# A change to a kernel

A Trainium2 kernel in Tile. Each change is traced through the code before it is run; then its result is given, and at the end why.

## The inputs

From the reference program:

~~~python
D_MODEL = 1024
BATCH = 1
SEQ = 512
DEPTH = 1
HEAD_DIM = 64
N_ATTN_HEADS = 8
ATTN_WIDTH = N_ATTN_HEADS * HEAD_DIM
N_SGU_GROUPS = 8
SGU_GROUP_DIM = 64
SGU_WIDTH = N_SGU_GROUPS * SGU_GROUP_DIM
MIX_WIDTH = ATTN_WIDTH + SGU_WIDTH
IN_WIDTH = 3 * ATTN_WIDTH + 2 * SGU_WIDTH
DILATION_PATTERNS = ((128, 1), (512, 4), (2048, 16))
SGU_CHUNK = 128
ROPE_THETA = 500000.0
ROT_DIM = HEAD_DIM // 4
N_GROUPS = 4
EXPERTS_PER_GROUP = 8
TOP_K = 2
EXPERT_FF = 256
LN_EPS = 1e-5
NEG_INF = -1e30
DEEPNORM_ALPHA = (2 * DEPTH) ** 0.25
DEEPNORM_BETA = (8 * DEPTH) ** -0.25
DEPTH_2 = 2
GRID_W = 64
NA_HEADS = D_MODEL // (4 * HEAD_DIM)
NA_WIN_H = 8
NA_WIN_W = 16
MLA_HEADS = 3 * D_MODEL // (8 * HEAD_DIM)
MLA_Q_LORA = D_MODEL // 4
MLA_KV_LORA = D_MODEL // 8
MLA_NOPE = 64
MLA_ROPE = 32
MLA_V = 64
MLA_BLOCK = 128
SWA_HEADS = 3 * D_MODEL // (8 * HEAD_DIM)
SWA_KV_HEADS = 2
SWA_WINDOW = 128
SWA_BLOCK = 128
ROPE_THETA_2 = 10000.0
N_EXPERTS = 16
EC_CAPACITY = 2
def setup_inputs(seed=0):
    out = dict(first_inputs(seed))
    for name, value in second_inputs(seed + 1).items():
        if name != "x":
            out[name + "_2"] = value
    return out
def setup_inputs(seed=0):
    import zlib
    import numpy as np
    out = dict(_drawn_inputs(seed))
    spreads = {}
    factors = {'sgu_ln_b': 6.145,
     'b_group': 6.335,
     'b_expert': 6.827,
     'mla_q_norm_2': 3.256,
     'swa_sink_2': 8.0}
    for name, (base, spread) in spreads.items():
        noise = np.random.default_rng([zlib.crc32(name.encode()), seed]).standard_normal(out[name].shape)
        drawn = base * np.exp(spread * noise) if base else spread * noise
        out[name] = __import__('jax').numpy.asarray(drawn.astype(out[name].dtype))
    for name, factor in factors.items():
        out[name] = (out[name] * factor).astype(out[name].dtype)
    return out
~~~

## The kernel

This version passes the check below. Parts that the changes do not touch are left out, as marked.

~~~python
import math
import numpy as np
import concourse.bacc as _bacc
import concourse.bass as bass
import concourse.tile as _tile
from concourse import mybir
from concourse.bass_utils import run_bass_kernel_spmd as _run
import concourse._compat as _compat
def _quiet(msg, *args, **kwargs):
    kwargs.pop("level", None)
_compat.warn_once_per_call_stack = _quiet
_compat.log.warn_once_per_call_stack = _quiet
# ... lines 13 to 16 left out
F = mybir.dt.float32
R = mybir.dt.float32r
# ... lines 19 to 22 left out
OP = mybir.AluOpType
AX = mybir.AxisListType
P = 128
NT = 4
D = 1024
NEG = -1e30
# ... lines 29 to 35 stand in the diff
PI_A = 6.28125
PI_B = 0.0019350051879882812
PI_C = float(np.float32(TWO_PI - PI_A - PI_B))
MAGIC = 12582912.0
# ... lines 40 to 52 left out
def _constants():
    c = {}
    i = np.arange(P)
    eye = np.eye(P, dtype=np.float32)
    x = np.arange(512)
    d = i[:, None] + 384 - x[None, :]
    mult = (d <= 128).astype(int) + (d % 4 == 0) + (d % 16 == 0)
    with np.errstate(divide="ignore"):
        mix = np.where((d >= 0) & (mult > 0), -np.log(np.maximum(mult, 1e-30)), -NEG).astype(np.float32)
# ... lines 62 to 71 stand in the diff
    parts = [("eye", eye), ("ones", ones), ("before", before), ("tok", tok), ("num", num), ("mix", mix), ("tril", tril),
             ("inv1", inv1), ("iota", iota), ("band", band)]
    for name, dim in (("64", 64), ("32", 32)):
        inv = (1.0 / (np.float32(10000.0) ** (np.arange(0, dim, 2, dtype=np.float32) / np.float32(dim)))).astype(np.float32)
        ang = (np.arange(512, dtype=np.float32)[:, None] * inv[None, :]).astype(np.float32)
        for f, g in (("cos", np.cos), ("sin", np.sin)):
            t = g(ang.astype(np.float64)).astype(np.float32).reshape(NT, P, dim // 2).transpose(1, 0, 2)
            parts.append((f + name, t.reshape(P, -1)))
        if dim == 32:
            both = ang.T[np.r_[0:16, 0:16]].astype(np.float64)
            turn = np.concatenate([np.ones((64, 512)), np.cos(both), np.sin(both) * np.repeat([[-1.0], [1.0]], 16, 0)])
            parts.append(("turn", (turn * -(96.0 ** -0.5)).astype(np.float32)))
    at = 0
    for name, a in parts:
        c[name] = (at, a.shape[1])
        at += a.shape[1]
    return c, np.ascontiguousarray(np.concatenate([a for _, a in parts], 1), dtype=np.float32)
CONST, CONST_ARRAY = _constants()
NA_TILES = [[(0, 128, 0)], [(192, 128, 128)], [(384, 128, 256)], [(128, 64, 0), (320, 64, 256)]]
def _window_bias(rpb):
    out = np.full((rpb.shape[0], P, 4, 4, 256), NEG, rpb.dtype)
    for i, pieces in enumerate(NA_TILES):
        at = 0
        for q0, n, k0 in pieces:
            q, k = np.arange(q0, q0 + n), np.arange(k0, k0 + 256)
# ... lines 97 to 100 left out
            out[:, at:at + n, :, i] = np.where(inside, rpb[:, :, dr, dc], rpb.dtype.type(NEG)).transpose(0, 2, 1, 3)
            at += n
    return out
def _layout(inp):
    a = {k: np.asarray(v) for k, v in inp.items()}
    out = {}
    def rows(w, per):
        return w.reshape(w.shape[0] // P, P, -1) if per is None else w
# ... lines 109 to 158 left out
class Rows:
    def __init__(self, tiles):
        self.tiles = tiles
    def __getitem__(self, at):
        p, t, *rest = at
        return self.tiles[t // 2][(p, t % 2, *rest)]
class Kernel:
# ... lines 166 to 169 left out
    def copy(self, out, in_, eng=None):
        nc = self.nc
        if eng is None:
# ... lines 173 to 180 left out
    def constants(self, pool, first, last, eng=None, bufs=None):
        a, (b, n) = CONST[first][0], CONST[last]
        t = pool.tile([P, b + n - a], F, name="cst", **({} if bufs is None else {"bufs": bufs}))
        (eng or self.nc.gpsimd).dma_start(t, self.I["const"][:, a:b + n])
        for name, (at, n) in CONST.items():
            if a <= at <= b:
                setattr(self, name, t[:, at - a:at - a + n])
    def quarter(self, i, shape, name):
        return self.wide.tile(shape, R, name=name, tag=f"w{i}")
# ... lines 190 to 192 left out
    def half(self, i, kind, n, side=None):
        return self.places.tile([P, n, 2048 // n], kind, name="half", tag=f"{side or self.free}{i}")
    def rows(self, side):
        return Rows([self.half(i, F, 2, side) for i in range(2)])
    def bcast_row(self, dst, name, lead=None, eng=None):
        src = self.I[name]
        if lead is not None:
# ... lines 200 to 202 left out
    def rsqrt(self, y, x, scale, eps):
# ... lines 204 to 207 left out
        nc.vector.tensor_scalar(a, x, scale, eps, op0=OP.mult, op1=OP.add)
        nc.vector.tensor_scalar(y.bitcast(I32), a.bitcast(I32), 1, None, op0=OP.logical_shift_right)
        nc.vector.tensor_scalar(y.bitcast(I32), y.bitcast(I32), -1.0, 1597463007.0, op0=OP.mult, op1=OP.add)
        nc.vector.tensor_scalar(a, a, -0.5, None, op0=OP.mult)
        for _ in range(3):
            nc.vector.tensor_tensor(t, y, y, OP.mult)
            nc.vector.tensor_tensor(t, t, a, OP.mult)
            nc.vector.scalar_tensor_tensor(y, t, 1.5, y, op0=OP.add, op1=OP.mult)
# ... lines 216 to 221 left out
    def unit(self, src, shape):
        k = self.ring_at
        self.ring_at += 1
        if k in self.once:
            t = self.once[k]()
        else:
            pool, tag = self.ring[(k - sum(x < k for x in self.once)) % len(self.ring)]
# ... lines 229 to 233 left out
    def split(self, pool, w, tag, bufs=None, scale=None):
        nc = self.nc
        kw = {} if bufs is None else {"bufs": bufs}
        t = pool.tile([P, 2] + list(w.shape[1:]), R, name=tag, tag=tag, **kw)
# ... lines 238 to 240 left out
    def transpose_split(self, src, hi, lo, gain=None, bias=None, tmp=None):
        nc = self.nc
        for j in range(8):
# ... lines 244 to 246 left out
            if gain is None:
                nc.scalar.activation(hi(j), ps, AF.Copy)
                nc.vector.tensor_tensor(lo(j), ps, hi(j), OP.subtract)
            elif bias is None:
# ... lines 251 to 253 left out
            else:
                g, b = gain[:, j:j + 1], bias[:, j:j + 1]
                x = tmp[0].tile([P, 512], F, name="p", tag="p", bufs=tmp[1])
                nc.vector.tensor_scalar(x, ps, g, b, op0=OP.mult, op1=OP.add)
                nc.scalar.activation(hi(j), x, AF.Copy)
                nc.vector.tensor_tensor(lo(j), x, hi(j), OP.subtract)
    def project(self, ws_pool, xT, unit, width, evac, tag="A"):
        acc = [self.psum.tile([P, 2, 256], F, name="acc", tag=tag, bufs=2 if tag == "A" else self.nS)
               for _ in range(2)]
        for jj in range(4):
            ws = self.split(ws_pool, unit[:, 2 * jj:2 * jj + 2, :], "ws")
            for j in range(2):
                k = 2 * jj + j
                for t in range(NT):
                    self.mm3(acc[t // 2][:, t % 2, :width],
                             (xT[0](k)[:, t * P:(t + 1) * P], xT[1](k)[:, t * P:(t + 1) * P]),
                             (ws[:, 0, j], ws[:, 1, j]),
# ... lines 271 to 275 left out
        ps = self.psum.tile([P, 512], F, name="pT", tag="T", bufs=2)
# ... lines 277 to 284 left out
        ps = self.psum.tile([P, 512], F, name="pT", tag="T", bufs=2)
        for t in range(NT):
            nc.tensor.transpose(ps[:, t * P:(t + 1) * P], src(t), self.eye)
        ps = order(ps)
        nc.scalar.activation(k1, ps, AF.Copy)
        nc.vector.tensor_tensor(k2, ps, k1, OP.subtract)
    def soft(self, work, pairs, keys, mask=None, sink=None, neg=True, pieces=((0, P, 0),)):
# ... lines 292 to 300 left out
        if mask is None:
            nc.vector.tensor_reduce(st[:, 0:1], s[:, :n], axis=AX.X, op=OP.min)
            src = s[:, :n]
        else:
            for a, b, k0 in pieces:
                nc.vector.tensor_tensor_reduce(p[a:b, :n], s[a:b, k0:k0 + n], mask[a:b], 1.0,
                                               (3e38 if neg else -3e38) if sink is None else sink[1],
                                               OP.add, OP.min if neg else OP.max, st[a:b, 0:1])
# ... lines 309 to 313 left out
        if sink is not None:
            nc.scalar.activation(st[:, 2:3], st[:, 0:1], AF.Exp, bias=sink[0])
            nc.vector.tensor_tensor(st[:, 1:2], st[:, 1:2], st[:, 2:3], OP.add)
# ... lines 317 to 325 left out
    def pv(self, o, pts, vs, at=0, m=P):
        n = len(vs[0])
        for b in range(n):
            for s in range(2):
                self.nc.tensor.matmul(o[64 * s:64 * s + 64], vs[s][b], pts[s][:, b * P + at:b * P + at + m],
                                      start=(b == 0), stop=(b == n - 1))
    def slots_of(self, pool, sel, n):
        nc = self.nc
        ps = self.psum.tile([P, 512], F, name="pS", tag="S", bufs=self.nS)
        for t in range(NT):
            for u in range(t + 1):
                nc.tensor.matmul(ps[:, t * n:(t + 1) * n], self.ones_b if u < t else self.before_b, sel[:, u],
                                 start=(u == 0), stop=(u == t))
        return ps[:, :NT * n].rearrange("p (t e) -> p t e", t=NT)
    def combine(self, pool, y, tok, h, by_half=False, old=None, bufs=1, both=False):
        nc = self.nc
# ... lines 342 to 348 stand in the diff
            order.sort(key=lambda x: x[1])
        for at, (t, n) in enumerate(order):
            tag = "OS"[at % 2] if both else "O"
            ps = self.psum.tile([P, 512], F, name="pO", tag=tag, bufs=self.nO)
            k = 0
            for q in range(len(ds)):
                for i in range(2):
                    nc.tensor.matmul(ps, ds[q][:, t * P:(t + 1) * P], y[q][i][:, n * 512:(n + 1) * 512],
                                     start=(k == 0), stop=(k == 2 * len(ds) - 1))
                    k += 1
            hs = h[:, t, n * 512:(n + 1) * 512]
            nc.vector.tensor_tensor(hs, ps, (old or h)[:, t, n * 512:(n + 1) * 512], OP.add)
# ... lines 361 to 364 left out
    def run(self, out, stop=None):
        nc, tc, I = self.nc, self.tc, self.I
        self.once, self.ring_at = {}, 0
        from contextlib import ExitStack
        with ExitStack() as es:
            perm = es.enter_context(tc.tile_pool(name="perm", bufs=1))
            self.places = es.enter_context(tc.tile_pool(name="places", bufs=1, reuse_waits="tile"))
# ... lines 372 to 374 left out
            self.mid = es.enter_context(tc.tile_pool(name="mid", bufs=2, reuse_waits="tile"))
# ... lines 376 to 379 left out
            self.h, self.free = h, _ = self.rows("a"), "b"
            self.constants(perm, "eye", "num", nc.scalar)
            for t in range(NT):
# ... lines 383 to 389 stand in the diff
                nc.gpsimd.dma_start(self.cols[:, l], I["cols2"][l])
            self.slot = perm.tile([P, NT, 32], F, name="slot")
            self.gate = perm.tile([P, NT, 32], F, name="gate")
# ... lines 393 to 412 left out
    def attention1(self):
        nc, tc, I, h = self.nc, self.tc, self.I, self.h
        from contextlib import ExitStack
        with ExitStack() as es:
            self.banks(es, 3, 1)
            self.bp = (5, 6)
            big = es.enter_context(tc.tile_pool(name="a1x", bufs=1, reuse_waits="tile"))
            ws = self.mid
            heads = tc.alloc_tile_pool(name="a1k", bufs=2, side="right", reuse_waits="tile")
            self.constants(big, "mix", "inv1")
# ... lines 423 to 429 left out
            nc.vector.tensor_tensor(ang, posf.unsqueeze(2).to_broadcast([P, NT, 8]),
                                    self.inv1[:, None, :].to_broadcast([P, NT, 8]), OP.mult)
            turns = big.tile([P, NT, 8], F, name="turns")
            nc.vector.tensor_scalar(turns, ang, 1.0 / TWO_PI, MAGIC, op0=OP.mult, op1=OP.add)
            nc.vector.tensor_scalar(turns, turns, MAGIC, None, op0=OP.subtract)
            for c in (PI_A, PI_B, PI_C):
                nc.vector.scalar_tensor_tensor(ang, turns, -c, ang, op0=OP.mult, op1=OP.add)
# ... lines 437 to 439 left out
            half = big.tile([P, NT, 8], F, name="half")
            nc.scalar.activation(sn[:, :, 1], ang, AF.Sin)
            nc.scalar.activation(half, ang, AF.Sin, scale=0.5)
            nc.vector.tensor_scalar(sn[:, :, 0], sn[:, :, 1], -1.0, None, op0=OP.mult)
            nc.vector.tensor_tensor(half, half, half, OP.mult)
            nc.vector.tensor_scalar(half, half, -2.0, 1.0, op0=OP.mult, op1=OP.add)
            for i in range(2):
                nc.vector.tensor_copy(cs[:, :, i], half)
            mix = [self.half(i, R, 4) for i in range(2)]
            q, k, v = [None] * 2, [None] * 2, [None] * 2
            u, vs = [pool.tile([P, NT, 512], F, name="uv", tag=tag, bufs=1) for pool, tag in self.v]
            def rotate(dst, t, n):
                x = dst[:, :, 0:16].rearrange("p n (s e) -> p n s e", s=2)
                a = heads.tile([P, n, 2, 8], F, name="ra", tag=f"ra{n}")
                for s in range(2):
                    nc.vector.tensor_tensor(a[:, :, s], x[:, :, 1 - s],
                                            sn[:, t, s][:, None, :].to_broadcast([P, n, 8]), OP.mult)
                nc.vector.tensor_tensor(x, x, cs[:, t][:, None].to_broadcast([P, n, 2, 8]), OP.mult)
                nc.vector.tensor_tensor(x, x, a, OP.add)
# ... lines 459 to 464 left out
            def evac_k(g):
                k[g] = heads.tile([P, NT, 4, 2, 64], F, name="k")
                def f(t, ps):
                    nc.scalar.activation(k[g][:, t], ps.rearrange("p (h e) -> p h e", h=4).unsqueeze(2)
                                         .to_broadcast([P, 4, 2, 64]), AF.Copy)
# ... lines 470 to 476 left out
            def evac_gelu(dst, half):
                def f(t, ps):
                    nc.scalar.activation(dst[:, t, half * 256:(half + 1) * 256], ps, AF.Gelu)
                return f
            def attend(g):
                for pr in range(2):
                    qs = [heads.tile([P, 512], R, name="qs", tag="qs", bufs=4) for _ in range(2)]
                    ks = [[heads.tile([P, 512], R, name="ks", tag="ks", bufs=8) for _ in range(2)] for _ in range(2)]
# ... lines 485 to 501 left out
            def proj(c, evac):
                w = self.unit(I["w1"][c], [P, 8, 256])
                self.project(ws, xT, w, 256, evac)
            def out(half, mx, then=lambda n: None):
                wo = [self.unit(I["wo1"][2 * half + b], [P, 2, D]) for b in range(2)]
                for n in range(4):
                    acc = [self.psum.tile([P, 2, 256], F, name="acc", tag="A", bufs=2) for _ in range(2)]
                    for b in range(2):
                        w = self.split(ws, wo[b][:, :, n * 256:(n + 1) * 256], "ws")
# ... lines 511 to 517 left out
                    for t in range(NT):
                        hs = h[:, t, n * 256:(n + 1) * 256]
                        nc.vector.scalar_tensor_tensor(hs, hs, 1.0 if half else ALPHA, acc[t // 2][:, t % 2],
                                                       op0=OP.mult, op1=OP.add)
# ... lines 522 to 532 left out
            self.ring = self.spots(self.more, N_RING2[0])
# ... lines 534 to 542 left out
            for g in range(0, 8, 4):
# ... lines 544 to 546 left out
                nc.vector.tensor_tensor(wst[:, g:g + 4], ps, self.tril[:, None, :].to_broadcast([P, 4, P]), OP.mult)
# ... lines 548 to 552 left out
            for t in range(NT):
                nc.vector.scalar_tensor_tensor(vs[:, t], vs[:, t], vm[:, t:t + 1], gb[0], op0=OP.subtract, op1=OP.mult)
                nc.vector.scalar_tensor_tensor(vs[:, t], vs[:, t], vr[:, t:t + 1], gb[1], op0=OP.mult, op1=OP.add)
            for g in range(8):
# ... lines 557 to 559 left out
                nc.vector.scalar_tensor_tensor(ug, ps, bsp[:, g:g + 1], ug, op0=OP.add, op1=OP.mult)
# ... lines 561 to 569 left out
            then = next(router)
            out(0, mix)
            out(1, smix, then)
            next(router, None)
    def router1(self):
        nc, tc, I, h = self.nc, self.tc, self.I, self.h
        slot, gate, cnt = self.slot, self.gate, self.cnt
        rt = tc.alloc_tile_pool(name="m1x", bufs=1, side="right", reuse_waits="tile")
# ... lines 578 to 584 left out
        nc.vector.tensor_tensor(wg, wr, lnc[:, 0].unsqueeze(2).to_broadcast([P, 8, 36]), OP.mult)
        wgs = self.split(rt, wg, "wgs")
        nc.vector.tensor_tensor(wr, wr, lnc[:, 1].unsqueeze(2).to_broadcast([P, 8, 36]), OP.mult)
        csum = rt.tile([P, 2, 36], F, name="csum")
        for i, w in enumerate((wg, wr)):
# ... lines 590 to 596 stand in the diff
                nc.vector.tensor_tensor(csum[:, 1], pb[:, :36], br, OP.add)
        lg = rt.tile([P, NT, 40], F, name="lg")
        nc.vector.memset(lg, -3e38)
        st = rt.tile([P, NT, 2, 6], F, name="lst")
        pl = self.psum.tile([P, 512], F, name="pS", tag="S", bufs=self.nS)
        def part(n):
            xh, xl = [rt.tile([P, 2, 512], R, name=m, tag=m, bufs=2) for m in ("rxh", "rxl")]
            for i in range(2):
# ... lines 605 to 608 left out
                nc.scalar.activation(xh[:, i], ps, AF.Copy)
                nc.vector.tensor_tensor(xl[:, i], ps, xh[:, i], OP.subtract)
                self.mm3(pl[:36], (wgs[:, 0, j], wgs[:, 1, j]), (xh[:, i], xl[:, i]), start=(j == 0), stop=(j == 7))
# ... lines 612 to 620 left out
        nc.vector.tensor_tensor(cor, csum[:, 0][:, None, :].to_broadcast([P, NT, 36]),
                                mr.unsqueeze(2).to_broadcast([P, NT, 36]), OP.mult)
        nc.vector.tensor_tensor(cor, csum[:, 1][:, None, :].to_broadcast([P, NT, 36]), cor, OP.subtract)
        lt = rt.tile([P, 512], F, name="lt")
        nc.scalar.activation(lt[:36], pl[:36], AF.Copy)
        p2 = self.psum.tile([P, NT, P], F, name="pT", tag="T", bufs=2)
        for t in range(NT):
            nc.tensor.transpose(p2[:, t, :36], lt[:36, t * P:(t + 1) * P], self.eye[:36, :36])
        l36 = rt.tile([P, NT, 36], F, name="l36")
        nc.vector.tensor_tensor(l36, p2[:, :, :36], r.unsqueeze(2).to_broadcast([P, NT, 36]), OP.mult)
        nc.vector.tensor_tensor(lg[:, :, 0:4], l36[:, :, 0:4], cor[:, :, 0:4], OP.add)
        nc.vector.tensor_tensor(lg[:, :, 8:40], l36[:, :, 4:36], cor[:, :, 4:36], OP.add)
# ... lines 633 to 639 left out
        i4 = self.num[:, 0:4]
        goh = rt.tile([P, NT, 4], F, name="goh")
        nc.vector.tensor_tensor(goh, i4[:, None, :].to_broadcast([P, NT, 4]),
                                gi[:, :, 0:1].to_broadcast([P, NT, 4]), OP.is_equal)
        pick = rt.tile([P, NT, 4, 8], F, name="pick")
        nc.vector.tensor_tensor(pick, lg[:, :, 8:40].rearrange("p t (g e) -> p t g e", g=4),
                                goh.unsqueeze(3).to_broadcast([P, NT, 4, 8]), OP.mult)
        el = rt.tile([P, NT, 8], F, name="el")
        nc.vector.tensor_tensor(pick[:, :, 0:2], pick[:, :, 0:2], pick[:, :, 2:4], OP.add)
        nc.vector.tensor_tensor(el, pick[:, :, 0], pick[:, :, 1], OP.add)
# ... lines 650 to 658 left out
        i32 = self.num[:, None, 0:32].to_broadcast([P, NT, 32])
        for s in range(2):
            nc.vector.scalar_tensor_tensor(ids[:, s], gi[:, :, 0], 8.0, ei[:, :, s], op0=OP.mult, op1=OP.add)
            nc.vector.tensor_tensor(oh[s], i32, ids[:, s].unsqueeze(2).to_broadcast([P, NT, 32]), OP.is_equal)
        sel = rt.tile([P, NT, 32], F, name="sel")
        selb = rt.tile([P, NT, 32], BF, name="selb")
        nc.vector.tensor_tensor(selb, oh[0], oh[1], OP.add)
        nc.vector.tensor_tensor(sel, oh[0], oh[1], OP.add)
        ps = self.slots_of(rt, selb, 32)
        nc.vector.scalar_tensor_tensor(slot, ps, 1.0, sel, op0=OP.add, op1=OP.mult)
        self.xe = self.half(1, F, 16).rearrange("p (q j) s -> p q j s", q=2)
        self.first = self.xe[:, 1, 0:4].rearrange("p t (e s) -> p t e s", e=2)
        for t in range(NT):
            self.onehot(self.first[:, t:t + 1], slot[:, t:t + 1], 0)
        ge = sel[:, :, 0:5]
        psel = rt.tile([P, NT], F, name="psel")
        nc.vector.tensor_tensor(ge[:, :, 0:4], lg[:, :, 0:4], mx[:, :, 0:1].to_broadcast([P, NT, 4]), OP.subtract)
        nc.vector.tensor_tensor(ge[:, :, 4], emx[:, :, 1], emx[:, :, 0], OP.subtract)
        nc.scalar.activation(ge, ge, AF.Exp)
        nc.vector.tensor_reduce(psel, ge[:, :, 0:4], axis=AX.X, op=OP.add)
        nc.vector.reciprocal(psel, psel)
        w = rt.tile([P, 2, NT], F, name="w12")
        nc.vector.tensor_scalar(w[:, 0], ge[:, :, 4], 1.0, None, op0=OP.add)
# ... lines 682 to 684 left out
        for s in range(2):
            nc.vector.tensor_tensor(oh[s], oh[s], w[:, s].unsqueeze(2).to_broadcast([P, NT, 32]), OP.mult)
        nc.vector.tensor_tensor(gate, oh[0], oh[1], OP.add)
        meta = self.meta1
        nc.vector.tensor_copy(meta[:, :, :, 0:2], gate.rearrange("p t (e c) -> p e t c", c=2))
        nc.vector.tensor_copy(meta[:, :, :, 2], self.tok[:, None, :].to_broadcast([P, 16, NT]))
        pc = self.psum.tile([P, 512], F, name="pS", tag="S", bufs=self.nS)
        for t in range(NT):
            nc.tensor.matmul(pc[:1, :32], self.ones_b[:, 0:1], selb[:, t], start=(t == 0), stop=(t == NT - 1))
# ... lines 694 to 698 left out
    def onehot(self, d, slot, pr):
        shape = list(d.shape)
        self.nc.vector.tensor_tensor(d, self.num[:, None, None, 1:65].to_broadcast(shape),
                                     slot[:, :, 2 * pr:2 * pr + 2].unsqueeze(3).to_broadcast(shape), OP.is_equal)
    def moe1(self):
# ... lines 704 to 706 left out
        with ExitStack() as es:
# ... lines 708 to 712 left out
            big = es.enter_context(tc.tile_pool(name="m1b", bufs=1, reuse_waits="tile"))
            self.constants(big, "iota", "iota", nc.scalar)
# ... lines 715 to 719 left out
            xe = self.xe
# ... lines 721 to 724 left out
            with ExitStack() as es2:
                pool = es2.enter_context(tc.tile_pool(name="m1p", bufs=2, reuse_waits="tile"))
                xg = self.half(0, F, 2)
# ... lines 728 to 730 left out
                def choose(pr):
                    d = self.first
                    if pr > 0:
                        d = pool.tile([P, NT, 2, 64], F, name="onehot", bufs=1)
                        self.onehot(d, slot, pr)
# ... lines 736 to 739 left out
                    tok = pool.tile([P, 1], F, name="tok", bufs=4)
                    gs = pool.tile([P, 1], F, name="gs", bufs=4)
                    nc.vector.tensor_copy(tok, pm[:, 2:3])
                    if pr > 1:
                        idx = pool.tile([P, 1], I32, name="idx", bufs=4)
                        nc.vector.tensor_scalar(idx, tok, -1.0, None, op0=OP.add)
# ... lines 746 to 776 left out
                of, ys, toks = {}, [], []
                for pr in range(16):
# ... lines 779 to 798 left out
                    _, gs, tok = of[pr]
# ... lines 800 to 807 left out
                    hT = pool.tile([P, 2, P], F, name="hT")
# ... lines 809 to 830 left out
                    ys, toks = [], []
# ... lines 832 to 858 left out
    def overflow1(self, pool, zd, slot, gate, cnt, gp, bp):
        nc, tc, I, h = self.nc, self.tc, self.I, self.h
        most = nc.values_load(cnt[0:1, 32:33], min_val=0, max_val=512)
        with tc.If(most > 64):
# ... lines 863 to 865 left out
            with tc.For_i(0, 32, 1) as e:
# ... lines 867 to 871 left out
                for t in range(NT):
# ... lines 873 to 891 left out
                    hT = pool.tile([P, 2, P], F, name="ohT", tag="hT")
# ... lines 893 to 909 left out
    def attention2(self, l):
        nc, tc, I, h = self.nc, self.tc, self.I, self.h
        from contextlib import ExitStack
        with ExitStack() as es:
            self.banks(es, 3, 1)
            self.bp = (4, 5)
            ws = self.mid
            work = tc.alloc_tile_pool(name="a2k", bufs=2, side="right", reuse_waits="tile")
# ... lines 918 to 964 left out
            def evac(u):
                places, at = [], 0
# ... lines 967 to 1111 left out
            def stacks(src):
                q = [work.tile([P, 512], R, name="qs", tag="qs", bufs=4) for _ in range(2)]
# ... lines 1114 to 1117 left out
            def swa(pr, q):
                o = self.psum.tile([P, 512], F, name="pO", tag="O", bufs=self.nO)
                for i in range(NT):
# ... lines 1121 to 1123 left out
                    for s in range(2):
                        hd = 2 * pr + s
                        k1, k2 = kst[hd // 3]
                        at = (a - i + 1) * P
                        kk = slice(a * P, b * P)
                        pts.append(self.soft(work, [(q[s][:, sl], k1[:, kk]), (q[s][:, sl], k2[:, kk])], (b - a) * P,
                                             mask=self.band[:, at:at + (b - a) * P],
# ... lines 1131 to 1134 left out
            def na_stacks(pr):
                if pr == 0:
                    both = work.tile([P, 2, 1024], F, name="bias", tag="c", bufs=1)
                    nc.gpsimd.dma_start(both, I["rpb"][l][:, 0:2])
                    bias = lambda s, i: both[:, s, 256 * i:256 * i + 256]
# ... lines 1140 to 1145 left out
                q = [work.tile([P, 512], R, name="qs", tag="qs", bufs=4) for _ in range(2)]
# ... lines 1147 to 1153 left out
            def na(pr, st):
                bias, q, kst = st
                o = self.psum.tile([P, 512], F, name="pO", tag="O", bufs=self.nO)
                for i, pieces in enumerate(NA_TILES):
                    pts = []
                    for s in range(2):
                        pairs, rows, at = [], [], 0
                        for x, (q0, n, k0) in enumerate(pieces):
                            rows.append((at, at + n, 256 * x))
                            at += n
# ... lines 1164 to 1168 left out
                    at = 0
                    for q0, n, k0 in pieces:
                        self.pv(o[:, q0:q0 + n], pts,
                                [[avc[:, k0 // P + b, (2 * pr + s) * 64:(2 * pr + s) * 64 + 64] for b in range(2)]
                                 for s in range(2)], at, n)
                        at += n
                nc.vector.tensor_copy(oT(pr).rearrange("p (r c) -> p c r", r=8), o.rearrange("p (c r) -> p c r", r=8))
            def out_group(js, g, at, then=lambda n: None):
                gr = group(js, g)
                parts = [pool.tile([P, 4, 512], R, name="op", tag=tag, bufs=1) for pool, tag in at]
# ... lines 1179 to 1192 left out
                for n in range(4):
                    acc = [self.psum.tile([P, 2, 256], F, name="acc", tag="A", bufs=2) for _ in range(2)]
                    for b, jj in two.items():
                        w = self.split(ws, wo[b][:, jj[0] % 2:jj[-1] % 2 + 1, n * 256:(n + 1) * 256], "ws")
# ... lines 1197 to 1201 left out
                    for t in range(NT):
                        hs = h[:, t, n * 256:(n + 1) * 256]
                        nc.vector.scalar_tensor_tensor(hs, acc[t // 2][:, t % 2], gr[:, t:t + 1], hs, op0=OP.mult,
                                                       op1=OP.add)
# ... lines 1206 to 1249 left out
            self.more = tc.alloc_tile_pool(name="more", bufs=1, side="right", reuse_waits="tile")
            more = self.spots(self.more, N_RING2[1])
            self.ring, self.ring_at = self.w[0:2] + more + self.w[2:] + self.base, 0
# ... lines 1253 to 1259 stand in the diff
            next(router, None)
    def router2(self, l):
        nc, tc, I, h = self.nc, self.tc, self.I, self.h
        cols, slot = self.cols[:, l], self.slot[:, :, 0:16]
        rt = self.rt = tc.alloc_tile_pool(name="f2x", bufs=1, side="right", reuse_waits="tile")
# ... lines 1265 to 1267 left out
        afs = rt.tile([P, 2, 2, 32], F, name="afs")
        nc.gpsimd.memset(afs, 0.0)
        top = rt.tile([64, 65], F, name="top")
# ... lines 1271 to 1282 stand in the diff
                g = cols[:, 16 + j:17 + j]
                nc.scalar.activation(xh, ps, AF.Copy, scale=g)
                nc.vector.scalar_tensor_tensor(xl, ps, g, xh, op0=OP.mult, op1=OP.subtract)
                self.mm3(pl[:16], (wrs[:, 0, j], wrs[:, 1, j]), (xh, xl), start=(j == 0), stop=(j == 7))
        yield part
        s4 = rt.tile([P, NT], F, name="s4")
# ... lines 1289 to 1295 stand in the diff
            nc.tensor.transpose(p2[:, t, :16], lt[:, t * P:(t + 1) * P], self.eye[:16, :16])
        lg = rt.tile([P, NT, 16], F, name="lg")
        nc.vector.tensor_tensor(lg, p2[:, :, :16], r.unsqueeze(2).to_broadcast([P, NT, 16]), OP.mult)
        mx = rt.tile([P, NT], F, name="mx")
        nc.vector.tensor_reduce(mx, lg, axis=AX.X, op=OP.max)
        nc.vector.tensor_tensor(lg, lg, mx.unsqueeze(2).to_broadcast([P, NT, 16]), OP.subtract)
        nc.scalar.activation(lg, lg, AF.Exp)
        nc.vector.tensor_reduce(mx, lg, axis=AX.X, op=OP.add)
        nc.vector.reciprocal(mx, mx)
        aff = afs[:, :, :, 0:16].rearrange("p u b e -> p b u e")
        nc.vector.tensor_tensor(aff, lg.rearrange("p (b u) e -> p b u e", b=2),
                                mx.rearrange("p (b u) -> p b u", b=2).unsqueeze(3).to_broadcast([P, 2, 2, 16]), OP.mult)
# ... lines 1308 to 1314 stand in the diff
            nc.vector.max(m8, af)
            if i < 7:
                nc.vector.match_replace(af, m8, af, -1.0)
        rev = rt.tile([16, 65], F, name="rev")
# ... lines 1319 to 1323 left out
        nc.vector.tensor_copy(tau, least.to_broadcast([16, P]))
# ... lines 1325 to 1327 left out
        least = p4[:, 0, :16].unsqueeze(1).unsqueeze(1).to_broadcast([P, 2, 2, 16])
        for i, op in enumerate((OP.is_gt, OP.is_equal)):
            nc.vector.tensor_tensor(selb[:, :, :, i], aff, least, op)
        sel = selb.rearrange("p b u i e -> p (b u) i e")
        ps = self.psum.tile([P, 512], F, name="pS", tag="S", bufs=self.nS)
        ps = ps[:, :NT * 32].rearrange("p (t i e) -> p t i e", t=NT, i=2)
        for t in range(NT):
            for i in range(2):
                some = [(self.ones_b if u < t else self.before_b, sel[:, u, i]) for u in range(t + 1)]
                if i:
                    some += [(self.ones_b, sel[:, u, 0]) for u in range(NT)]
                for k, (a, b) in enumerate(some):
                    nc.tensor.matmul(ps[:, t, i], a, b, start=(k == 0), stop=(k == len(some) - 1))
        at = rt.tile([P, NT, 2, 16], F, name="at")
        nc.vector.scalar_tensor_tensor(at, ps, 1.0, sel, op0=OP.add, op1=OP.mult)
        nc.vector.tensor_tensor(slot, at[:, :, 0], at[:, :, 1], OP.add)
# ... lines 1344 to 1347 left out
        nc.vector.tensor_copy(meta[:, :, :, 4], self.tok[:, None, :].to_broadcast([P, 4, NT]))
        nc.vector.tensor_copy(meta[:, :, :, 5], r[:, None, :].to_broadcast([P, 4, NT]))
        rt.release()
    def ffn2(self, l):
        nc, tc, I, h = self.nc, self.tc, self.I, self.h
        from contextlib import ExitStack
        gain, slot, meta = self.cols[:, l, 16:24], self.slot[:, :, 0:16], self.meta2
# ... lines 1355 to 1370 stand in the diff
                n = 2 if pr == 0 else 4
                for j in range(0, 8, n):
                    ps = self.psum.tile([P, n, P], F, name="pS", tag="S", bufs=self.nS)
                    for i in range(n):
# ... lines 1375 to 1381 stand in the diff
                pm = self.psum.tile([P, 512], F, name="pS", tag="S", bufs=self.nS)
                for t in range(NT):
                    nc.tensor.matmul(pm[:6, :P], meta[:, pr // 2, t], dv[:, t], start=(t == 0), stop=(t == NT - 1))
                m2 = pool.tile([6, 2, 2, 64], F, name="m2", bufs=1)
                nc.vector.tensor_copy(m2, pm[:6, :P].rearrange("p (e s) -> p e s", e=2).unsqueeze(2)
                                      .to_broadcast([6, 2, 2, 64]))
                pm = self.psum.tile([P, 2, 6], F, name="pT", tag="T", bufs=2)
                for e in range(2):
                    nc.tensor.transpose(pm[:, e], m2[:, e].rearrange("p a s -> p (a s)"), self.eye[:6, :6])
                gs = pool.tile([P, 2], F, name="gs")
                tok = pool.tile([P, 1], F, name="tk")
                nc.vector.tensor_copy(gs, pm[:, :, 5])
                for e in range(2):
                    c = 2 * (pr % 2) + e
                    nc.vector.tensor_tensor(gs[64:128, e:e + 1], gs[64:128, e:e + 1], pm[64:128, e, c:c + 1], OP.mult)
                    sl = slice(64 * e, 64 * e + 64)
                    nc.vector.tensor_copy(tok[sl], pm[sl, e, 4:5])
                yield gs, tok
            for pr in range(8):
# ... lines 1401 to 1407 stand in the diff
                    for b in range(4):
# ... lines 1409 to 1427 stand in the diff
                            nc.tensor.transpose(ph[:, j], gv[:, 4 * jj + j], self.eye)
                        sa = pool.tile([P, 4, 64], F, name="sa", bufs=1)
                        nc.scalar.activation(sa, ph[:, :, 0:64], AF.Silu)
                        nc.vector.tensor_tensor(hT[:, 4 * jj:4 * jj + 4], ph[:, :, 64:128], sa, OP.mult)
                    py = self.psum.tile([P, 512], F, name="pO", tag="O", bufs=self.nO)
                    for b in range(4):
                        w = self.unit(I["wdown"][l][ex][2 * b:2 * b + 2].rearrange("j p d -> p j d"), [P, 2, D])
                        for j in range(2):
                            for s in range(2):
                                nc.tensor.matmul(py[64 * s:64 * s + 64], hT[:, 2 * b + j], w[:, j, s * 512:(s + 1) * 512],
                                                 start=(b == 0 and j == 0), stop=(b == 3 and j == 1))
                    to = slice(64 * e, 64 * e + 64)
                    if y is None:
                        y = self.early.tile([P, 2, D], R, name="y", tag="y")
                    for s in range(2):
                        part = py[64 * s:64 * s + 64]
# ... lines 1444 to 1454 stand in the diff
        self.ring, self.ring_at, self.once = self.base, 0, {}
        self.h, self.free = new, "ab"["ba".index(self.free)]
    def final(self, out):
# ... lines 1458 to 1472 left out
def build(arrays, dump=None, cls=Kernel):
    nc = _bacc.Bacc("TRN2", target_bir_lowering=False, num_devices=1)
    I = {n: nc.dram_tensor(n, a.shape, mybir.dt.from_np(a.dtype), kind="ExternalInput").ap()
# ... lines 1476 to 1485 left out
~~~

## The check

Each version is built for the chip and then run in the instruction-level simulator with its race detector on. The run must end, and the outputs must be finite and agree with the reference within bounds. A version can fail by a data race, a semaphore race, a deadlock, NaN or inf, wrong values, a read of memory that it has not written, or a refusal by the build. The simulator fills memory that was never written with NaN and refuses most reads of bytes that still belong to an earlier tile. Tile gives a tile its slot at its first write; tiles of one tag take their slots in the order in which the code first writes them, while other ready work may be reordered; a deadlock over slots is found when the kernel is built.

## Change 1, to the kernel above

~~~diff
--- before.py
+++ after.py
@@ -29,7 +29,7 @@
 N_RING = 2
 LO_POOL = True
 PT_EVAC = "ssv"
-N_RING2 = (7, 11)
+N_RING2 = (7, 12)
 N_LATE = 2
 ALPHA = 2.0 ** 0.25
 TWO_PI = 2.0 * math.pi
@@ -62,10 +62,10 @@
     y = np.arange(384)
     band = np.where((y[None, :] >= i[:, None]) & (y[None, :] <= i[:, None] + 256), 0.0, -NEG).astype(np.float32)
     before = (i[:, None] < i[None, :]).astype(np.float32)
-    ones = np.ones((P, P), np.float32)
+    ones = np.ones((P, 32), np.float32)
     iota = np.broadcast_to(np.arange(1, 513, dtype=np.float32)[None, :], (P, 512))
     tok = (np.arange(NT)[None, :] * P + i[:, None] + 1).astype(np.float32)
-    num = np.broadcast_to(np.arange(65, dtype=np.float32)[None, :], (P, 65))
+    num = np.broadcast_to(np.arange(129, dtype=np.float32)[None, :], (P, 129))
     tril = (i[:, None] <= i[None, :]).astype(np.float32)
     inv1 = (500000.0 ** (-np.arange(0, 16, 2, dtype=np.float32) / np.float32(16))).astype(np.float32)
     inv1 = np.broadcast_to(inv1[None, :], (P, 8))
@@ -342,7 +342,12 @@
         ds = []
         for q, tk in enumerate(tok):
             d = pool.tile([P, 512], R, name="scatter", tag="scatter", bufs=bufs)
-            nc.vector.tensor_scalar(d, self.iota, tk, None, op0=OP.is_equal)
+            if self.iota is not None:
+                nc.vector.tensor_scalar(d, self.iota, tk, None, op0=OP.is_equal)
+            else:
+                for t in range(NT):
+                    nc.vector.tensor_scalar(d[:, t * P:(t + 1) * P], self.num[:, 1:129], float(t * P), tk, op0=OP.add,
+                                            op1=OP.is_equal)
             ds.append(d)
         order = [(t, n) for t in range(NT) for n in range(2)]
         if by_half:
@@ -383,7 +388,7 @@
                 nc.sync.dma_start(h[:, t], I["x"][t])
             self.ones_b = perm.tile([P, P], BF, name="ones_b")
             self.before_b = perm.tile([P, P], BF, name="before_b")
-            nc.vector.tensor_copy(self.ones_b, self.ones)
+            nc.vector.memset(self.ones_b, 1.0)
             nc.vector.tensor_copy(self.before_b, self.before)
             self.cols = perm.tile([P, 2, 27], F, name="cols")
             for l in range(2):
@@ -590,7 +595,9 @@
             wsum = rt.tile([P, 36], F, name="wsum", tag="wsum", bufs=2)
             nc.vector.tensor_reduce(wsum, w.rearrange("p j e -> p e j"), axis=AX.X, op=OP.add)
             pb = self.psum.tile([P, 512], F, name="pS", tag="S", bufs=self.nS)
-            nc.tensor.matmul(pb[:, :36], self.ones, wsum, start=True, stop=True)
+            for i in range(4):
+                nc.tensor.matmul(pb[32 * i:32 * i + 32, :36], self.ones, wsum, start=True, stop=True,
+                                 tile_position=(0, 32 * i))
             if i == 0:
                 nc.vector.tensor_copy(csum[:, 0], pb[:, :36])
             else:
@@ -1253,7 +1260,7 @@
             self.early = tc.alloc_tile_pool(name="f2y", bufs=1, reuse_waits="tile")
             self.once = {11: lambda: self.early.tile([P, 2 * D], F, name="unit", tag="y")}
             for i in range(2):
-                self.once[17 + i] = lambda i=i: self.half(i, F, 1)[:, 0]
+                self.once[18 + i] = lambda i=i: self.half(i, F, 1)[:, 0]
             router = self.router2(l)
             then = next(router)
             out_group([0, 1], 0, [(self.places, self.free + "1")], then)
@@ -1271,12 +1278,13 @@
         nc.gpsimd.memset(top, 2.0)
         ss = rt.tile([P, NT, 4], F, name="ss")
         pl = self.psum.tile([P, 512], F, name="pS", tag="S", bufs=self.nS)
+        rx = self.half(0, R, 4)
         def part(n):
             for t in range(NT):
                 junk = rt.tile([P, 256], F, name="junk", tag="junk", bufs=1)
                 nc.scalar.activation(junk, h[:, t, n * 256:(n + 1) * 256], AF.Square, accum_out=ss[:, t, n:n + 1])
             for j in range(2 * n, 2 * n + 2):
-                xh, xl = [rt.tile([P, 512], R, name=m, tag=m, bufs=2) for m in ("rxh", "rxl")]
+                xh, xl = rx[:, j % 2], rx[:, 2 + j % 2]
                 ps = self.psum.tile([P, 512], F, name="pT", tag="T", bufs=2)
                 for t in range(NT):
                     nc.tensor.transpose(ps[:, t * P:(t + 1) * P], h[:, t, j * P:(j + 1) * P], self.eye)
@@ -1289,7 +1297,7 @@
         nc.vector.tensor_reduce(s4, ss, axis=AX.X, op=OP.add)
         r = rt.tile([P, NT], F, name="r")
         self.rsqrt(r, s4, 1.0 / D, 1e-6)
-        lt = rt.tile([P, 512], F, name="lt", tag="rxh", bufs=2)[:16]
+        lt = rt.tile([P, 512], F, name="lt")[:16]
         nc.scalar.activation(lt, pl[:16], AF.Copy)
         p2 = self.psum.tile([P, NT, P], F, name="pT", tag="T", bufs=2)
         for t in range(NT):
@@ -1308,7 +1316,7 @@
         p3 = self.psum.tile([P, 512], F, name="pT", tag="T", bufs=2)
         for u in range(2):
             nc.tensor.transpose(p3[:64, u * P:(u + 1) * P], afs[:, u].rearrange("p b e -> p (b e)"), self.eye)
-        af = rt.tile([P, 512], F, name="af", tag="rxl", bufs=2)[:64, 0:256]
+        af = rt.tile([64, 256], F, name="af")
         nc.vector.tensor_copy(af, p3[:64, 0:256])
         for i in range(8):
             m8 = top[:, 1 + 8 * i:9 + 8 * i]
@@ -1355,16 +1363,17 @@
         with ExitStack() as es:
             self.banks(es, 2, 2)
             pool = es.enter_context(tc.tile_pool(name="f2p", bufs=2, reuse_waits="tile"))
-            self.constants(pool, "iota", "iota", bufs=1)
-            xe = pool.tile([P, 2, 8, P], F, name="xe", bufs=1)
+            self.iota = None
+            xe = pool.tile([P, 8, P], F, name="xe", bufs=1)
             y = None
-            onehot = self.mid.tile([P, 2, NT, 2, 64], F, name="onehot", tag="ws")
+            both = self.mid.tile([P, 2, 512], F, name="onehot", tag="ws")
+            d = both[:, 0].rearrange("p (t e s) -> p t e s", t=NT, e=2)
+            hT = both[:, 1].rearrange("p (j s) -> p j s", j=8)
             gu = self.mid.tile([P, D], F, name="gu", tag="ws")
             old = h
             def dispatch(pr):
-                d = onehot[:, pr % 2]
                 for t in range(NT):
-                    nc.vector.tensor_tensor(d[:, t], self.iota[:, None, 0:64].to_broadcast([P, 2, 64]),
+                    nc.vector.tensor_tensor(d[:, t], self.num[:, None, 1:65].to_broadcast([P, 2, 64]),
                                             slot[:, t, 2 * pr:2 * pr + 2].unsqueeze(2).to_broadcast([P, 2, 64]),
                                             OP.is_equal)
                 dv = d.rearrange("p t e s -> p t (e s)")
@@ -1375,7 +1384,7 @@
                         for t in range(NT):
                             nc.tensor.matmul(ps[:, i], h[:, t, (j + i) * P:(j + i + 1) * P], dv[:, t],
                                              start=(t == 0), stop=(t == NT - 1))
-                    nc.vector.tensor_tensor(xe[:, pr % 2, j:j + n], ps,
+                    nc.vector.tensor_tensor(xe[:, j:j + n], ps,
                                             gain[:, j:j + n].unsqueeze(2).to_broadcast([P, n, P]), OP.mult)
                     if pr == 0 and j < 6:
                         yield
@@ -1401,7 +1410,7 @@
                 if pr == 0:
                     nxt = dispatch(0)
                 else:
-                    gs, tok = at
+                    gs, toks = at
                 for e in range(2):
                     ex = 2 * pr + e
                     pg = [self.psum.tile([P, 512], F, name="acc", tag="A", bufs=2) for _ in range(2)]
@@ -1409,19 +1418,20 @@
                         if pr == 0 and e == 0:
                             at = next(nxt)
                             if b == 3:
-                                gs, tok = at
+                                gs, toks = at
                         w = [self.unit(I[n][l][ex][2 * b:2 * b + 2].rearrange("j p d -> p j d"), [P, 2, D])
                              for n in ("wgate", "wup")]
                         for j in range(2):
-                            x = xe[:, pr % 2, 2 * b + j, 64 * e:64 * e + 64]
+                            x = xe[:, 2 * b + j, 64 * e:64 * e + 64]
                             for n in range(2):
                                 for s in range(2):
                                     nc.tensor.matmul(pg[n][64 * s:64 * s + 64], x, w[s][:, j, n * 512:(n + 1) * 512],
                                                      start=(b == 0 and j == 0), stop=(b == 3 and j == 1))
                     nc.scalar.activation(gu[:, 0:512], pg[0], AF.Copy, scale=gs[:, e:e + 1])
                     nc.vector.tensor_scalar(gu[:, 512:1024], pg[1], gs[:, e:e + 1], None, op0=OP.mult)
+                    if e == 1 and pr < 7:
+                        at = next(dispatch(pr + 1))
                     gv = gu.rearrange("p (j k) -> p j k", j=8)
-                    hT = pool.tile([P, 8, 64], F, name="hT", bufs=1)
                     for jj in range(2):
                         ph = self.psum.tile([P, 4, P], F, name="pT", tag="T", bufs=2)
                         for j in range(4):
@@ -1444,11 +1454,9 @@
                         sl = slice(s * 512, (s + 1) * 512)
                         nc.scalar.activation(y[to, 0, sl], part, AF.Copy)
                         nc.vector.tensor_tensor(y[to, 1, sl], part, y[to, 0, sl], OP.subtract)
-                    if e == 0 and pr < 7:
-                        at = next(dispatch(pr + 1))
                 if pr == 0:
                     new = self.rows(self.free)
-                self.combine(pool, [[y[:, 0], y[:, 1]]], [tok], new, l == 0 and pr == 7, old)
+                self.combine(pool, [[y[:, 0], y[:, 1]]], [toks], new, l == 0 and pr == 7, old)
                 old = new
         self.early.release()
         self.more.release()
~~~

### Trace

1. The hunks in order.
   - `N_RING2` second entry goes from 11 to 12: one more ring spot in pool `more` for `attention2`.
   - Constants: `ones` shrinks from 128 to 32 columns, and `num` grows from 65 to 129 columns.
   - `combine`: a second way of building the scatter matrix, from `self.num`, when `self.iota` is None.
   - `ones_b` is memset to 1.0 instead of being copied from `ones`.
   - `router1`: one 128-column matmul becomes four 32-column ones into `pb`, PSUM tag S, in a loop over `i`.
   - `once` keys move from 17 and 18 to 18 and 19.
   - `router2`: `rxh`/`rxl` tiles become quarters of `self.half(0, R, 4)`; `lt` and `af` get tags of their own.
   - `ffn2`: no iota load, single-buffered `xe` and `d`, and `hT` moved into the `ws` tile beside `d`. `dispatch(pr + 1)` moves from the end of e=0 to the middle of e=1, and `tok` is renamed `toks`.

2. Constants. `eye` to `num` is loaded into perm by `constants(perm, "eye", "num", nc.scalar)`. Its width changes by -96 + 64 = -32 floats, which is 128 bytes less per partition. Offsets are derived from `a.shape[1]`, so later names follow. `self.ones` is now `[128, 32]`. Its printed users are the removed copy into `ones_b` and the matmul in `router1`. The memset writes bf16 1.0, the value that the copy gave. `before_b` still reads the `[128, 128]` `before`.

3. `combine` values. `iota` column c held c+1 for c in 0..511. In the new form, block t column c holds `num[1+c] + 128*t` = c+1+128t. For t=0 that gives 1..128, for t=1 129..256, and for t=3 385..512. These are the same integers, exact in fp32. The operand scalars are an immediate 0.0, 128.0, 256.0 or 384.0 and the pointer `tk`. The order, add then is_equal, matches `iota == tk`. `num[:, 1:129]` lies inside 129 columns. `moe1` calls with `iota` loaded by its own `constants(big, "iota", "iota", nc.scalar)` before any None is set.

4. `router1` operands. For i = 0..3 the output is `pb[32i:32i+32, :36]`, lhsT is `[128, 32]` of ones, rhs is `wsum` `[128, 36]`, and the tile position is (0, 32i). The Trainium skill, in its page on TensorE, requires a column tile to match the output's start partition at 0/32/64/96, and here it does. The PSUM page says `first_mm` clears a bank by the quadrants written, so the four starts do not clear one another. Each 32-row block receives the column sums over all 128 partitions, so `pb` as a whole equals the old product.

5. `router1` control flow. The enclosing statement is `for i, w in enumerate((wg, wr)):`. The added statement inside it is `for i in range(4):`. Which `i` does the following `if i == 0:` see? By hand:
   - Outer trip 0: i=0 and w=wg. `wsum` is reduced and `pb` is formed. The inner loop leaves i=3. `if i == 0` is false, so the else branch runs `tensor_tensor(csum[:, 1], pb[:, :36], br, OP.add)`.
   - Outer trip 1: enumerate sets i=1 and w=wr. The inner loop leaves i=3, and the else branch runs again, overwriting `csum[:, 1]` with the right value.

   `nc.vector.tensor_copy(csum[:, 0], pb[:, :36])` is therefore never issued.

6. Does anything else fill `csum[:, 0]`? The tile is `rt.tile([P, 2, 36], F, name="csum")`, made fresh just before the loop. The whole body of the loop up to the else is printed, and it holds the only writer of half 0. Lines 612 to 620 are left out, but the passing version had its write in the branch that is now dead, so a second writer there would have had no purpose. The reader is printed: `nc.vector.tensor_tensor(cor, csum[:, 0][:, None, :]..., mr..., OP.mult)`. It reads 36 floats per partition that this tile never received. `rt` is pool `m1x` on the right side, where `a1k` and the `more` pool are also placed, so those bytes either are fresh NaN or belong to an earlier tile. The second case is refused outright, and the first is a read of unwritten memory.

7. Could the result be unused? `cor` is subtracted into itself and then added into `lg[:, :, 0:4]` and `lg[:, :, 8:40]`, which choose the groups and experts. The read is on the live path of every run.

8. `router2`. `rx = self.half(0, R, 4)` is `[P, 4, 512]` under tag free+"0". For j even it uses quarters 0 and 2; for j odd, quarters 1 and 3. Each j writes `xh` and `xl` and then `mm3` reads them. With j+2 the same quarter is rewritten, a tracked write-after-read within one tile. Whether an attention tile still holds free+"0" in lines 1179 to 1249 cannot be seen. The `op` tile of the last `out_group` goes under free+"1". Units 18 and 19 take `half(0)` and `half(1)` in the order of the weight stream; their exact moment depends on unprinted ring code.

9. Space of that change: `rxh` and `rxl` with two buffers of 2048 bytes each freed 8192 bytes. `lt` adds 2048 and `af` adds 1024. The extra ring spot goes to `more`. The total cannot be formed from the printed lines.

10. `ffn2` for pr=0: `dispatch(0)` yields at j=0, 2 and 4, then finally with gs and tok. `b == 3` takes the last one. At e=1, after both `gu` evacuations, `next(dispatch(1))` overwrites `xe`. All matmuls on `xe` for pr=0 stand earlier in the code, so Tile orders the overwrite behind them. For pr=1..6, n=4 and the generator reaches its only yield in one call. At pr=7 nothing is dispatched.

11. `gs` and tok across the move: `gs` for pr is last read by the `gu` scaling before the new dispatch. `toks` keeps the old tuple until `combine`, and tag `tk` has two slots, so pr and pr+1 coexist. `d` is finished with before `hT` of e=1 is written, and they occupy separate halves of `both`: 512 floats each, 4*2*64 = 512 and 8*64 = 512. `mid` tag `ws` has two slots, taken by `both` and `gu` as `onehot` and `gu` were.

12. Weighing. Slot or space trouble from `rx` or the twelfth ring spot is possible but rests on unseen lines. The shadowed `i` is certain on every schedule: `csum[:, 0]` is read unwritten in `router1`, well ahead of the second layer. The forecast is a read of memory never written or still another tile's. NaN on the way is the nearest alternative name for the same fault.

Verdict before the run: it reads memory that it has not written, or goes out of bounds (chance of passing: 3 in 100).

### Result

The version read memory that it had not written, or went out of bounds.

~~~text
RuntimeError: Attempt to read data for sbuf tensor csum_2248 (id: 245) accessed memory that's uninitialized
~~~

## Trying a fix

Step 5 found this fault. The tensor of the message, `csum_2248`, is the `csum` tile whose half 0 no instruction writes once the added `for i in range(4):` leaves `i` at 3. The repair has to keep the outer `i` intact, so the inner loop needs a name of its own.

~~~diff
--- before.py
+++ after.py
@@ -596,7 +596,7 @@
             nc.vector.tensor_reduce(wsum, w.rearrange("p j e -> p e j"), axis=AX.X, op=OP.add)
             pb = self.psum.tile([P, 512], F, name="pS", tag="S", bufs=self.nS)
-            for i in range(4):
-                nc.tensor.matmul(pb[32 * i:32 * i + 32, :36], self.ones, wsum, start=True, stop=True,
-                                 tile_position=(0, 32 * i))
+            for c in range(4):
+                nc.tensor.matmul(pb[32 * c:32 * c + 32, :36], self.ones, wsum, start=True, stop=True,
+                                 tile_position=(0, 32 * c))
             if i == 0:
                 nc.vector.tensor_copy(csum[:, 0], pb[:, :36])
~~~

With the loop variable renamed to `c`, trip 0 copies `pb` into `csum[:, 0]` and trip 1 adds `br` into `csum[:, 1]`, so `cor` reads written bytes. The rename adds no tile, no instruction and no space. The build already got through to simulation, which speaks against a slot deadlock or a space refusal. What remains is a second fault in `router2` or `ffn2` that the early stop hid, such as the quarters of `rx` or the shifted `once` keys. Chance of passing: 85 in 100.

The patched version passed the check.

The pass confirms that the rename alone was enough for this check; the patched version was not run on a chip. It cures the fault, since the copy into `csum[:, 0]` is issued again, and it gives up nothing: the four 32-column matmuls and every other hunk stay. The hunks in `router2` and `ffn2` passed together with it, and no run tested any of them alone.

## Why change 1 failed

The deciding rule is Python's, and it comes from the code: a `for` loop inside another that uses the same name rebinds it, and the name keeps its last value after the inner loop ends. Before the change a single matmul stood where the inner loop now stands, and nothing between the `enumerate` line and `if i == 0:` rebound `i`, so each half got its own branch.

On a chip. The harm would be there too (not run): `cor` would be formed from whatever bytes lie in `csum[:, 0]`, and it feeds the logits that choose groups and experts.

The trace in hindsight. The forecast was right and reached the real cause. Step 5 decided it by running both outer trips and finding `i` at 3 each time; steps 6 and 7 followed the missing write to its reader. Step 6 left open fresh bytes or an earlier tile's; the message says uninitialized, which settles it. The pass of the patched version settles, for the check, the doubts about `rx` in step 8 and about the twelfth ring spot in step 9, since it keeps both. Those two rested on left-out lines. Step 11 has a slip that does not touch the forecast: `toks` holds the old tile, not a tuple; the tuple is `at`, which the new dispatch rebinds. Step 6 also argued partly from purpose, that a second writer in unseen lines would be pointless; the message bears that out.

To carry over. When a change wraps a statement in a new Python loop inside an existing one, check whether its index name is tested or used after the new loop, and run each outer trip with the value that the inner loop leaves.
